# A change to a kernel

A Trainium2 kernel in Tile. Each change is traced through the code before it is run; then its result is given, and at the end why.

## The inputs

From the reference program:

~~~python
D_MODEL = 1024
BATCH = 1
SEQ = 512
DEPTH = 2
N_MIXERS = 2
CHUNK = 64
RMS_EPS = 1e-6
RWKV_HEAD = 64
RWKV_HEADS = D_MODEL // RWKV_HEAD
DECAY_LORA = max(32, int(round(1.8 * D_MODEL ** 0.5 / 32)) * 32)
A_LORA = max(32, int(round(1.8 * D_MODEL ** 0.5 / 32)) * 32)
GATE_LORA = max(32, int(round(0.6 * D_MODEL ** 0.8 / 32)) * 32)
GN_EPS = 64e-5
N_SHIFT_MIX = 6
SGU_BLOCK = 128
D_SGU = D_MODEL
SGU_GROUPS = 8
SGU_GROUP_DIM = D_SGU // SGU_GROUPS
LN_EPS = 1e-5
D_FF = -(-8 * D_MODEL // (3 * 256)) * 256
N_A = (DEPTH + 1) // N_MIXERS + (0 if N_MIXERS == 2 else 0)
N_B = DEPTH // N_MIXERS
kernel_name = "rwkv7_sgu_interleaved_sandwich_trunk"
_drawn_inputs = setup_inputs
def setup_inputs(seed: int = 0) -> dict:
    key = jax.random.key(seed)
    ks = jax.random.split(key, 32)
    D = D_MODEL
    nrm = lambda k, shape, scale: jax.random.normal(k, shape, jnp.float32) * scale
    return {
        "x": nrm(ks[0], (BATCH, SEQ, D), 1.0),
        "norm_gains": 1.0 + nrm(ks[1], (DEPTH, 4, D), 0.1),
        "rwkv_mix": jax.random.uniform(ks[2], (N_A, N_SHIFT_MIX, D), jnp.float32),
        "rwkv_w_rkv": nrm(ks[3], (N_A, 3, D, D), D ** -0.5),
        "rwkv_w0": jax.random.uniform(ks[4], (N_A, D), jnp.float32, -6.5, -1.5),
        "rwkv_w1": nrm(ks[5], (N_A, D, DECAY_LORA), D ** -0.5),
        "rwkv_w2": nrm(ks[6], (N_A, DECAY_LORA, D), 0.5 * DECAY_LORA ** -0.5),
        "rwkv_a0": nrm(ks[7], (N_A, D), 0.1),
        "rwkv_a1": nrm(ks[8], (N_A, D, A_LORA), D ** -0.5),
        "rwkv_a2": nrm(ks[9], (N_A, A_LORA, D), 0.5 * A_LORA ** -0.5),
        "rwkv_g1": nrm(ks[10], (N_A, D, GATE_LORA), D ** -0.5),
        "rwkv_g2": nrm(ks[11], (N_A, GATE_LORA, D), GATE_LORA ** -0.5),
        "rwkv_k_k": 0.85 + nrm(ks[12], (N_A, D), 0.05),
        "rwkv_k_a": 1.0 + nrm(ks[13], (N_A, D), 0.05),
        "rwkv_r_k": -0.04 + nrm(ks[14], (N_A, RWKV_HEADS, RWKV_HEAD), 0.02),
        "rwkv_gn_w": 1.0 + nrm(ks[15], (N_A, D), 0.1),
        "rwkv_gn_b": nrm(ks[16], (N_A, D), 0.02),
        "rwkv_w_o": nrm(ks[17], (N_A, D, D), D ** -0.5),
        "sgu_w_in": nrm(ks[18], (N_B, D, 2 * D_SGU), D ** -0.5),
        "sgu_b_in": nrm(ks[19], (N_B, 2 * D_SGU), 0.02),
        "sgu_ln_w": 1.0 + nrm(ks[20], (N_B, D_SGU), 0.1),
        "sgu_ln_b": nrm(ks[21], (N_B, D_SGU), 0.02),
        "sgu_ws": nrm(ks[22], (N_B, SGU_GROUPS, SGU_BLOCK, SGU_BLOCK), SGU_BLOCK ** -0.5),
        "sgu_bs": 1.0 + nrm(ks[23], (N_B, SGU_GROUPS, SGU_BLOCK), 0.1),
        "sgu_w_out": nrm(ks[24], (N_B, D_SGU, D), D_SGU ** -0.5),
        "ffn_w_gate": nrm(ks[25], (DEPTH, D, D_FF), D ** -0.5),
        "ffn_w_up": nrm(ks[26], (DEPTH, D, D_FF), D ** -0.5),
        "ffn_w_down": nrm(ks[27], (DEPTH, D_FF, D), D_FF ** -0.5),
    }
def setup_inputs(seed=0):
    import zlib
    import numpy as np
    out = dict(_drawn_inputs(seed))
    spreads = {}
    factors = {'rwkv_w1': 3.001,
     'rwkv_w2': 2.974,
     'rwkv_gn_b': 2.967,
     'sgu_b_in': 4.129,
     'sgu_ln_b': 7.808}
    for name, (base, spread) in spreads.items():
        noise = np.random.default_rng([zlib.crc32(name.encode()), seed]).standard_normal(out[name].shape)
        drawn = base * np.exp(spread * noise) if base else spread * noise
        out[name] = __import__('jax').numpy.asarray(drawn.astype(out[name].dtype))
    for name, factor in factors.items():
        out[name] = (out[name] * factor).astype(out[name].dtype)
    return out
~~~

## The kernel

This version passes the check below. Parts that the changes do not touch are left out, as marked.

~~~python
from contextlib import ExitStack
import concourse.bass as bass
import concourse.tile as tile
from concourse import mybir
from concourse.masks import make_identity
F32 = mybir.dt.float32
F32R = mybir.dt.float32r
I32 = mybir.dt.int32
AF = mybir.ActivationFunctionType
ALU = mybir.AluOpType
P = 128
T = 512
D = 1024
KT = D // P
TT = T // P
H2 = 8
C = 64
NC = T // C
DFF = 2816
NJ = DFF // P
RMS_EPS = 1e-6
GN_EPS = 64e-5
LN_EPS = 1e-5
LN_HALF = -0.6931471805599453
BANKS_RWKV = dict(pa=(0,), pl=(1, 2), pt=(3, 4), pb=(5, 6), pe=(0, 7, 3, 4), us=(0,), yp=(7,), mp=(5,), pf=(6,),
                  h0=(1, 3, 5, 7), h1=(2, 4, 0, 6), tr=(1, 2))
BANKS = dict(pa=(3, 4, 0, 7), pb=(1, 2, 5, 6), h0=(1, 2, 5, 6), h1=(3, 4, 0, 7), tr=(1, 2, 5, 6))
SLOTS = 17
E2 = 7
PLAN = "P0 E0 P1 P2 E1 P3 I0 E2 E3 X0 F0 B0 V0 F1 V1 B1 S0 I1 F2 V2 S1 B2 N0 V3 F3 N1 S2 B3 N2 S3 N3".split()
XV = "xxxeeees"
XSLOTS = 13
LAG = 2
DECAY = 0.5 * 0.6065306597126334
class Norm:
    def __init__(self, trunk, col):
        self.k, self.col = trunk, col
        self.hT, self.xts, self.y = [], [], []
# ... lines 39 to 51 left out
    def finish(self):
        k = self.k
        junk = k.sm.tile([P, D], F32, name="hn", tag="hn", bufs=2)
        for xt in self.xts:
            s = [k.sumsq(xt[:, c:c + 512], junk[:, c:c + 512]) for c in (0, 512)]
            y = k.sm.tile([P, 1], F32, name="y2", tag="y2", bufs=8)
            self.y.append(k.rsqrt1(s[1], k.part(s[0], 1.0 / D, RMS_EPS), 1.0 / D, y))
    def row(self):
        k, nc = self.k, self.k.nc
        t = k.sm.tile([P, D], F32, name="hn", tag="hn", bufs=2)
        yb, dg = t[:, 0:T], t[:, T:2 * T]
        pt = k.bank("tr", "yb")
        for tt in range(TT):
            nc.gpsimd.tensor_scalar(dg[:, tt * P:(tt + 1) * P], k.ident, self.y[tt][:, 0:1], None, op0=ALU.mult)
        nc.tensor.matmul(pt, k.ones, dg, start=True, stop=True)
        nc.scalar.copy(yb, pt)
        return yb
class Trunk:
    def __init__(self, ctx, tc, ins, out):
# ... lines 71 to 75 left out
        self.const = ep(tc.tile_pool(name="const", bufs=1))
        self.wp = ep(tc.tile_pool(name="wp", bufs=2))
        self.xp = ep(tc.tile_pool(name="xp", bufs=TT))
        self.f0p = ep(tc.tile_pool(name="f0p", bufs=2))
        self.gp = ep(tc.tile_pool(name="gp", bufs=2))
        self.sm = ep(tc.tile_pool(name="sm", bufs=4))
        self.sp = ep(tc.tile_pool(name="sp", bufs=1))
        self.wx, self.nw = None, 0
        self.side = nc.vector
        self.ps = ep(tc.tile_pool(name="ps", bufs=1, space=bass.MemoryType.PSUM))
        self.tags, self.turn = BANKS_RWKV, {}
        self.ident = self.const.tile([P, P], F32, name="ident")
        make_identity(nc, self.ident)
        self.ones = self.const.tile([P, P], F32, name="ones")
        nc.gpsimd.memset(self.ones, 1.0)
        nc.scalar.activation(self.small("rr"), self.ones[:, 0:1], AF.Sqrt)
    def bank(self, tag, name):
        use = self.tags[tag]
        n = self.turn.get(use, 0)
        self.turn[use] = n + 1
        return self.ps.tile([P, 512], F32, name=name, tag=f"b{use[n % len(use)]}", bufs=1)
    def pa(self, name="pa"):
        return self.bank("pa", name)
    def pb(self, name="pb"):
        return self.bank("pb", name)
    def accs(self, half):
        return [self.bank("h1" if half else "h0", "acc") for _ in range(TT)]
    def slot(self, shape, dt, name, tag="s"):
        if tag == "x":
            return self.sx.tile(shape, dt, name=name, tag="x", bufs=XSLOTS)
        return self.sp.tile(shape, dt, name=name, tag="s", bufs=SLOTS)
    def split(self, hi, lo, src):
        self.nc.scalar.copy(hi, src)
        self.nc.vector.tensor_tensor(lo, src, hi.bitcast(F32), op=ALU.subtract)
    def weight(self, src, pool=False, spare=None):
        nc = self.nc
        shape = [P] + list(src.shape[1:])
        raw = self.wp.tile(shape, F32, name="wraw", tag="wraw", bufs=2)
# ... lines 114 to 118 left out
        else:
            hi = wp.tile(shape, F32R, name="whi", tag="whi", bufs=2)
            lo = wp.tile(shape, F32R, name="wlo", tag="wlo", bufs=2)
# ... lines 122 to 127 left out
    def mm3(self, out, lhs, rhs, start, stop):
        mm = self.nc.tensor.matmul
        mm(out, lhs[0], rhs[0], start=start, stop=False)
        mm(out, lhs[0], rhs[1], start=False, stop=False)
        mm(out, lhs[1], rhs[0], start=False, stop=stop)
    def rsqrt(self, ss, n, scale, eps):
        nc, sm = self.nc, self.sm
        v = nc.vector
        a = sm.tile([P, n], F32, name="nr_a", tag="nr_a")
        v.tensor_scalar(a, ss, scale, eps, op0=ALU.mult, op1=ALU.add)
        h = sm.tile([P, n], I32, name="nr_h", tag="nr_h")
        v.tensor_scalar(h, a.bitcast(I32), 1, None, op0=ALU.arith_shift_right)
        y = sm.tile([P, n], F32, name="nr_y", tag="nr_y")
        v.tensor_scalar(y.bitcast(I32), h, -1.0, float(0x5F3759DF), op0=ALU.mult, op1=ALU.add)
        t = sm.tile([P, n], F32, name="nr_t", tag="nr_t")
        for _ in range(3):
# ... lines 144 to 147 left out
    def bcast_row(self, row):
        t = self.gp.tile([P, D], F32, name="gain", tag="gain", bufs=2)
        self.nc.gpsimd.dma_start(out=t, in_=row.partition_broadcast(P))
        return t
    def small(self, name):
        return self.sm.tile([P, 1], F32, name=name, tag=name, bufs=6 if name in ("rc", "rh") else 4)
    def sumsq(self, src, junk):
        s = self.small("ss")
        self.nc.scalar.activation(junk, src, AF.Square, accum_out=s)
        return s
    def part(self, s, scale, eps):
        g = self.side
        c, h = self.small("rc"), self.small("rh")
        g.tensor_scalar(c, s, scale, eps, op0=ALU.mult, op1=ALU.add)
        g.tensor_scalar(h, s, -0.5 * scale, -0.5 * eps, op0=ALU.mult, op1=ALU.add)
        return c, h
    def rsqrt1(self, s, part, scale, y=None):
        nc, v = self.nc, self.nc.vector
        c, h = part
        r, m, t = (self.small(n) for n in ("rr", "rm", "rt"))
        y = self.small("ry") if y is None else y
        nc.scalar.activation(r, s, AF.Sqrt, scale=scale, bias=c[:, 0:1])
        self.side.tensor_scalar(m, s, -0.5 * scale, h[:, 0:1], op0=ALU.mult, op1=ALU.add)
        v.reciprocal(r, r)
        v.scalar_tensor_tensor(t, r, m[:, 0:1], r, op0=ALU.mult, op1=ALU.mult)
        v.scalar_tensor_tensor(y, t, 1.5, r, op0=ALU.add, op1=ALU.mult)
        return y
    def rows_T(self, xt, bank):
        for q in range(2):
            pt = bank("ptr")
            for j in range(4):
                kt = q * 4 + j
                self.nc.tensor.transpose(pt[:, j * P:(j + 1) * P], xt[:, kt * P:(kt + 1) * P], self.ident)
            yield [(q * 4 + j, pt[:, j * P:(j + 1) * P]) for j in range(4)]
    def prenorm(self, col):
        return Norm(self, col)
    def start_x(self, xts, norm):
        for tt in range(TT):
            norm.step(tt, xts[tt])
        norm.finish()
    def out_proj(self, acts, wrows, nk, row, xts, store=None, tail=3, norm=None, spare=None):
# ... lines 189 to 195 left out
        def mms(half, k, tt, w):
            tok = slice(tt * P, (tt + 1) * P)
            hi, lo = acts(k)
            self.mm3(accs[half][tt], (hi[:, tok], lo[:, tok]), w, k == 0, k == nk - 1)
        def unit(half, u):
            own = spare if half and u < nu - late[1] else None
            hi, lo = self.weight(wrows(u)[:, :, cols[half]], spare=own)
            return [(2 * u + j, (hi[:, j, :], lo[:, j, :])) for j in range(2)]
        def first(half):
            accs[half] = self.accs(half)
            for u in range(nu - late[half]):
                for k, w in unit(half, u):
                    for tt in range(TT):
                        mms(half, k, tt, w)
        def post0(tt, junk):
            acc = accs[0][tt]
            s = self.sumsq(acc, junk)
            if tt % 2 == 0:
                f0.append(self.f0p.tile([P, 2, 512], F32, name="f0", tag="f0", bufs=2))
            v.tensor_tensor(f0[-1][:, tt % 2, :], acc, gain[:, cols[0]], op=ALU.mult)
            part.append(self.part(s, 1.0 / D, RMS_EPS))
            if tt == (0 if spare else TT - 1):
                nc.scalar.activation(junk[:, 0:1], part[tt][0], AF.Sqrt)
        def post1(tt, hn):
            acc, lo, hi = accs[1][tt], hn[:, 0:512], hn[:, 512:1024]
            s = self.sumsq(acc, lo)
            v.tensor_tensor(hi, acc, gain[:, cols[1]], op=ALU.mult)
            y = self.rsqrt1(s, part[tt], 1.0 / D)
            for f, c in ((f0[tt // 2][:, tt % 2, :], cols[0]), (hi, cols[1])):
                v.scalar_tensor_tensor(xts[tt][:, c], f, y[:, 0:1], xts[tt][:, c], op0=ALU.mult, op1=ALU.add)
                if store is not None and tt == TT - 1:
                    nc.sync.dma_start(out=store[tt * P:(tt + 1) * P, c], in_=xts[tt][:, c])
            if store is not None and tt < TT - 1:
                nc.sync.dma_start(out=store[tt * P:(tt + 1) * P, :], in_=xts[tt])
        hn_tile = lambda: self.sm.tile([P, D], F32, name="hn", tag="hn", bufs=2)
# ... lines 231 to 250 left out
    def ffn(self, li, xts, norm, store=None, nxt=None):
# ... lines 252 to 258 left out
        def products(j, ws, acc, a, b):
            for w, ps in zip(ws, acc):
                for kt in range(KT):
                    self.mm3(ps[:, a:b], (w[0][:, kt, :], w[1][:, kt, :]), (hT[kt][:, 0, a:b], hT[kt][:, 1, a:b]),
                             kt == 0, kt == KT - 1)
        first = []
        for j in range(NJ):
# ... lines 266 to 275 left out
            sg = self.fp.tile([P, T], F32, name="sg", tag="sg", bufs=1)
# ... lines 277 to 285 left out
    def load_features(self):
# ... lines 287 to 294 left out
        for n, group in enumerate(groups):
            size = sum(cnt for _, _, cnt in group)
            rows = self.slot([P, D], F32, "frows")[0:size, 0:P]
            vecT = self.const.tile([P, size], F32, name=f"vecT{n}")
# ... lines 299 to 306 left out
        def turn(n):
            vecT, rows, size = turns[n]
            pt = self.bank("pl", "vt")
            nc.tensor.transpose(pt[:, 0:size], rows, self.ident[0:size, 0:size])
            nc.vector.tensor_copy(vecT, pt[:, 0:size])
        turn(0)
        self.features = lambda: turn(1)
    def rwkv(self, x0, nxt):
        nc, i, tc = self.nc, self.i, self.tc
        v, a, g = nc.vector, nc.scalar, nc.gpsimd
        mm = nc.tensor.matmul
        with ExitStack() as ctx:
            ep = ctx.enter_context
            rp = ep(tc.tile_pool(name="rp", bufs=1))
            dp = ep(tc.tile_pool(name="dp", bufs=1, space=bass.MemoryType.DRAM))
            Vd = dp.tile([T, D], F32, name="Vd")
            sa = [dp.tile([P, 2, NC, 2, C], F32, name="sa") for _ in range(4)]
            sb = [dp.tile([P, 2, NC, 2, C], F32, name="sb") for _ in range(4)]
            od = dp.tile([KT, P, T], F32, name="od")
            Td = [dp.tile([P, 16, C], F32, name="Td") for _ in range(4)]
            def e(name, shape=(P, T), dt=F32):
                return rp.tile(list(shape), dt, name=name, tag="e", bufs=2)
            def el(name, shape=(P, T), dt=F32):
                return rp.tile(list(shape), dt, name=name, tag="el", bufs=2)
            def e2(name, shape=(P, 2, T), dt=F32):
                return rp.tile(list(shape), dt, name=name, tag="e2", bufs=E2)
            def s4(name, shape, dt=F32):
                return self.slot(shape, dt, name)
            def xslot(name, shape, dt=F32):
                return self.xp.tile(shape, dt, name=name, tag="x", bufs=TT)
            def gslot(name, shape):
                return self.gp.tile(shape, F32, name=name, tag="gain", bufs=2)
            mk2 = rp.tile([P, 2, C], F32, name="mk2")
            g.memset(mk2, 1.0)
            for r in (0, 64):
                for j, op in ((0, ALU.is_gt), (1, ALU.is_ge)):
                    g.affine_select(out=mk2[r:r + 64, j, :], in_=mk2[r:r + 64, j, :], compare_op=op,
                                    fill=0.0, base=0, pattern=[[1, C]], channel_multiplier=-1)
            rmask = rp.tile([P, NC, C], mybir.dt.bfloat16, name="rmask")
            g.memset(rmask, 1.0)
            g.memset(rmask[:, :, 0:1], 0.0)
            bones = rp.tile([P, P], F32, name="bones")
# ... lines 349 to 351 left out
            lnh = rp.tile([P, 1], F32, name="lnh")
            g.memset(lnh, LN_HALF)
            hsel = rp.tile([P, 2], F32, name="hsel")
# ... lines 355 to 357 left out
            id32 = rp.tile([P, 32], F32, name="id32")
# ... lines 359 to 361 left out
            LA = rp.tile([P, 2, 2, NC, 32], F32, name="LA")
            LB = rp.tile([P, 2, 2, NC, 32], F32, name="LB")
            f16 = rp.tile([P, 1], F32, name="f16")
# ... lines 365 to 388 left out
            halfb = rp.tile([P, 2, KT], F32, name="halfb")
            v.tensor_scalar(halfb[:, 0, :], self.vec["rwkv_w0"], 0.5, None, op0=ALU.mult)
            v.tensor_scalar(halfb[:, 1, :], self.vec["rwkv_a0"], -0.5, None, op0=ALU.mult)
            hka = rp.tile([P, 2, KT], F32, name="hka")
            v.tensor_scalar(hka[:, 0, :], self.vec["rwkv_k_a"], -1.0, None, op0=ALU.mult)
            v.tensor_scalar(hka[:, 1, :], self.vec["rwkv_k_a"], -1.0, 2.0, op0=ALU.mult, op1=ALU.add)
            nkk = rp.tile([P, KT], F32, name="nkk")
# ... lines 396 to 398 left out
            omix = rp.tile([P, 48], F32, name="omix")
# ... lines 400 to 403 left out
            def mixed(c, kt):
                t = e("xs")
                if xx:
                    v.scalar_tensor_tensor(t, xx[kt // 2][:, kt % 2, :], mixv(c, kt), hk(kt), op0=ALU.mult, op1=ALU.add)
                    return t
                a.activation(t, hk(kt), AF.Copy, scale=omixv(c, kt))
                v.scalar_tensor_tensor(t, hs(kt), mixv(c, kt), t, op0=ALU.mult, op1=ALU.add)
                return t
            def mixed_split(c, where):
                r = []
                for kt in range(KT):
                    t = mixed(c, kt)
                    new = dict(x=xslot, s=s4, e=e2)[where[kt]]
                    s = new("xsp", [P, 2, T], F32R)
                    self.split(s[:, 0, :], s[:, 1, :], t)
                    r.append(s)
                return r
# ... lines 421 to 440 left out
            hid = rp.tile([P, 2, T], F32R, name="hid", tag="hid", bufs=1)
            self.split(hid[:, 0, :], hid[:, 1, :], hf)
            def feat_proj(w, xs, p):
                acc = self.bank("pl", "proj")
                hi, lo = self.weight(w.rearrange("(kt p) n -> p kt n", p=P)[:, :, p * P:(p + 1) * P])
                for kt in range(KT):
                    self.mm3(acc, (hi[:, kt, :], lo[:, kt, :]), (xs[kt][:, 0, :], xs[kt][:, 1, :]), kt == 0, kt == KT - 1)
                return acc
            def kr_proj(b):
                o = []
                for w, xs, n in ((wrkv[1], xk, "k"), (wrkv[0], xr, "r")):
                    t = e2(n)
                    for q in q2:
                        a.copy(t[:, q, :], feat_proj(w, xs, 2 * b + q))
                    o.append(t)
                return o
            sg = rp.tile([P, 2, T], F32R, name="sg")
            sgb = rp.tile([96, T], F32R, name="sgb")
# ... lines 459 to 487 left out
            def v_proj(xs, qts):
                for qt in qts:
                    cols = slice(qt * 256, qt * 256 + 256)
                    acc = [self.pb("v") for _ in range(2)]
                    for u in range(2):
                        hi, lo = self.weight(wrkv[2].rearrange("(u j p) n -> u p j n", p=P, j=4)[u][:, :, cols])
                        for j in range(4):
                            kt = 4 * u + j
                            for tt in range(TT):
                                tok = slice(tt * P, (tt + 1) * P)
                                self.mm3(acc[tt // 2][:, (tt % 2) * 256:(tt % 2) * 256 + 256],
                                         (xs[kt][:, 0, tok], xs[kt][:, 1, tok]), (hi[:, j, :], lo[:, j, :]),
                                         kt == 0 and tt % 2 == 0, kt == KT - 1 and tt % 2 == 1)
                    for n in range(2):
                        t = e("vev")
                        a.copy(t, acc[n])
                        nc.sync.dma_start(out=Vd.rearrange("(n j p) f -> n p j f", p=P, j=2)[n][:, :, cols],
                                          in_=t.rearrange("p (j f) -> p j f", j=2))
            fv = lambda n, p: self.vec[n][:, p:p + 1]
            def small_split(name, src_fn, b):
                raw = rp.tile([P, 2 * P], F32, name=name, tag="ss_raw", bufs=1)
                src_fn(raw, slice(b * 2 * P, (b + 1) * 2 * P))
                hi = rp.tile([P, 2 * P], F32R, name=name + "h", tag="ss_hi", bufs=2)
                lo = rp.tile([P, 2 * P], F32R, name=name + "l", tag="ss_lo", bufs=2)
                self.split(hi, lo, raw)
                return hi, lo
            def load_wa2(raw, cs):
                nc.sync.dma_start(out=raw[0:64], in_=i["rwkv_w2"][0][:, cs])
                nc.sync.dma_start(out=raw[64:128], in_=i["rwkv_a2"][0][:, cs])
            def load_g2(raw, cs):
                nc.sync.dma_start(out=raw, in_=i["rwkv_g2"][0][0:P, cs])
# ... lines 519 to 521 left out
            def early(b, k, r):
                with tc.high_priority():
                    wh, wl = small_split("wa2", load_wa2, b)
                    pc = rp.tile([P, 2, NC], F32, name="pc", tag="pc", bufs=4)
                    pr = lambda q: 2 * b + q
                    fcs = lambda q: slice(q * P, (q + 1) * P)
                    tw, ta = (self.f0p.tile([P, 2, T], F32, name=n, tag="f0", bufs=2) for n in ("tw", "ta"))
# ... lines 529 to 580 left out
                    for q in q2:
                        v.scalar_tensor_tensor(ta[:, q, :], r[:, q, :], fv("rwkv_r_k", pr(q)), kp[:, q, :], op0=ALU.mult, op1=ALU.mult)
                        for c in range(NC):
                            tt, par = c // 2, c % 2
                            mm(bps[par * 64:par * 64 + 64, (tt * 2 + q) * 2:(tt * 2 + q) * 2 + 2], ta[:, q, c * C:(c + 1) * C],
                               hsel, start=True, stop=True)
                    BN = rp.tile([P, TT, 2, 2], F32, name="bn", tag="bn", bufs=4)
                    v.tensor_copy(BN.rearrange("p t q h -> p (t q h)"), bps[:, 0:16])
                    v.tensor_tensor(sv(r), sv(r), Ppf[:, :, 1:C + 1], op=ALU.mult)
                    v.tensor_tensor(flat(kp), flat(kp), flat(Pi), op=ALU.mult)
                    for n, t in enumerate((ma, r)):
                        nc.sync.dma_start(out=sa[b][:, :, :, n, :].rearrange("p q c t -> p (q c) t"), in_=sv(t))
                    for hd in range(2):
                        for n, t in ((hd, kk), (1 - hd, kp)):
                            nc.sync.dma_start(out=sb[b][head[hd], :, :, n, :].rearrange("p q c t -> p (q c) t"), in_=sv(t)[head[hd]])
                    return dict(pc=pc, BN=BN)
            def front(b, o):
                MV, ST, BX = {}, {}, {}
                for hh in range(2):
                    st = ST[hh] = e2("ST", (P, 2, 4, 2, C))
                    nc.sync.dma_start(out=st.rearrange("p q c n t -> p q (c n t)"),
                                      in_=sb[b][:, :, 4 * hh:4 * hh + 4].rearrange("p q c n t -> p q (c n t)"))
                    for q in q2:
                        mv = MV[hh, q] = s4("MV", [P, 4, 2, 2, C])
                        for hd in range(2):
                            g.memset(mv[head[1 - hd], :, :, hd], 0.0)
                            nc.sync.dma_start(out=mv[head[hd], :, :, hd].rearrange("p c n t -> p (c n) t"),
                                              in_=sa[b][head[hd], q, 4 * hh:4 * hh + 4].rearrange("p c n t -> p (c n) t"))
                for hh, q in units:
                    st, mv = ST[hh][:, q], MV[hh, q]
                    bx = BX[hh, q] = s4("BX", [P, 4, 4, C])
                    for hd in range(2):
                        g.tensor_copy(bx[head[hd], 2 + hd], self.ident[head[hd], head[hd]].unsqueeze(1).broadcast_to([64, 4, C]))
                    for hd in range(2):
                        rows, other = head[hd], head[1 - hd]
                        lm = self.bank("pl", "lm")
                        for cc in range(4):
                            mm(lm[:, cc * P:(cc + 1) * P], st[:, cc].rearrange("p n t -> p (n t)"), mv[:, cc, :, hd, :], start=True, stop=True)
                        lv = lm.rearrange("p (c a t) -> p c a t", c=4, a=2)
                        v.tensor_tensor(mv[other, :, :, hd], lv[other],
                                        mk2[other].unsqueeze(1).broadcast_to([64, 4, 2, C]), op=ALU.mult)
                        a.copy(bx[rows, 1], lv[rows, :, 1, :])
                    v.tensor_tensor(bx[:, 1], bx[:, 1], mk2[:, 1:2, :].broadcast_to([P, 4, C]), op=ALU.mult)
                    sf = st.rearrange("p c n t -> p c (n t)")
                    pt = self.bank("pl", "bkt")
                    for cc in range(4):
                        nc.tensor.transpose(pt[:, cc * P:(cc + 1) * P], sf[:, cc], self.ident)
                    pv = pt.rearrange("p (c h f) -> p c h f", c=4, h=2)
                    for hd in range(2):
                        rows, other = head[hd], head[1 - hd]
                        a.copy(bx[rows, 0], pv[rows, :, hd])
                        a.copy(bx[other, 2 + hd], pv[other, :, hd])
                o.update(MV=MV, BX=BX)
            def inverses(n):
                Dm = self.sm.tile([P, 2, 528], F32, name="hn", tag="hn", bufs=2)
                g.memset(full(Dm), 0.0)
                g.memset(Dm.rearrange("p b r -> p (b r)")[:, 0:1024:33], 1.0)
                LX = e2("LX", (P, 2, 528))
                LAu, LBu = (t.rearrange("p b q c t -> p (b q c) t") for t in (LA, LB))
                v.transpose(full(LX), LAu.rearrange("p u t -> p t u"))
                a.activation(LAu[:, :, 16:32], LAu[:, :, 16:32], AF.Copy, scale=f16[:, 0:1])
                g.memset(LAu[:, :, 0:16], 0.0)
                LXd, Dmd = diag(LX), diag(Dm)
                for j in range(15):
                    m = 15 - j
                    tm = rp.tile([P, 2, 64], F32, name="tm", tag="tm", bufs=1)
                    tv = tm[:, :, 0:m * (j + 1)].rearrange("p b (i c) -> p b i c", c=j + 1)
                    v.tensor_tensor(tv, LXd[:, :, j + 1:16, j:j + 1].broadcast_to([P, 2, m, j + 1]),
                                    Dmd[:, :, j:j + 1, 0:j + 1].broadcast_to([P, 2, m, j + 1]), op=ALU.mult)
                    v.tensor_tensor(Dmd[:, :, j + 1:16, 0:j + 1], Dmd[:, :, j + 1:16, 0:j + 1], tv, op=ALU.add)
                Dn = self.sm.tile([P, 32, 32], F32, name="hn", tag="hn", bufs=2)
                Dt = e2("Dt", (P, 32, 32))
                v.transpose(Dn.rearrange("p u s -> p s u"), full(Dm).rearrange("p t s -> p s t"))
                v.transpose(Dt.rearrange("p u t -> p t u"), full(Dm))
                for b in (0, 1):
                    merge(2 * n + b, *(t[:, 16 * b:16 * b + 16] for t in (LAu, LBu, Dn, Dt)))
            def merge(b, LAu, LBu, Dn, Dt):
# ... lines 658 to 678 left out
                for z, hd, x in quarters:
                    (a.copy if x else v.tensor_copy)(Tt[z:z + 32, :, 32 * x:32 * x + 32],
                                                     Tp[z:z + 32, :].rearrange("p (u t) -> p u t", t=32))
                Q2p = self.bank("pt", "Q2p")
                for u in range(16):
                    for z in (0, 64):
                        mm(Q2p[z + 32:z + 64, u * 32:(u + 1) * 32], LBu[z:z + 32, u, :], Dn2[z:z + 32, u, :], start=True, stop=True)
                Q2 = el("Q2", (P, 16, 32))
                a.copy(Q2[32:64].rearrange("p u s -> p (u s)"), Q2p[32:64, :])
                v.tensor_copy(Q2[96:128].rearrange("p u s -> p (u s)"), Q2p[96:128, :])
                T2p = self.bank("pt", "T2p")
                for u in range(16):
                    for z in (0, 64):
                        mm(T2p[z:z + 32, u * 32:(u + 1) * 32], Q2[z + 32:z + 64, u, :], Tt[z + 32:z + 64, u, 32:64], start=True, stop=True)
                for z, cp in ((0, a.copy), (64, v.tensor_copy)):
                    cp(Tt[z:z + 32, :, 32:64], T2p[z:z + 32, :].rearrange("p (u t) -> p u t", t=32))
                nc.sync.dma_start(out=Td[b], in_=Tt)
            def back(b, o):
                MV, BX = o["MV"], o["BX"]
                Tt = s4("Tt", [P, 16, C])
                nc.sync.dma_start(out=Tt, in_=Td[b])
                MVt = {}
                for hh in range(2):
                    mt = gslot("MVt", [P, 2, 4, P])
                    for q in q2:
                        pt = self.bank("pl", "mvt")
                        for cc in range(4):
                            nc.tensor.transpose(pt[:, cc * P:(cc + 1) * P], MV[hh, q][:, cc, 0].rearrange("p h t -> p (h t)"),
                                                self.ident)
                        MVt[hh, q] = mt[:, q]
                        a.copy(mt[:, q].rearrange("p c f -> p (c f)"), pt)
                for hh, q in units:
                    mp, mt, mv, bx = self.bank("mp" if b else "pt", "mp"), MVt[hh, q], MV[hh, q], BX[hh, q]
                    for cc in range(4):
                        for rows in head:
                            mm(mp[rows, cc * P:(cc + 1) * P], Tt[rows, q * NC + 4 * hh + cc, :], mt[rows, cc, :], start=True, stop=True)
                    a.copy(mt.rearrange("p c f -> p (c f)"), mp)
                    for hd in range(2):
                        rows, other = head[hd], head[1 - hd]
                        gh = self.bank("pt", "gh")
                        for cc in range(4):
                            mm(gh[:, cc * P:(cc + 1) * P], mt[rows, cc, :], bx[rows, 0:2, cc, :], start=True, stop=True)
                        gv = gh.rearrange("p (c a t) -> p a c t", c=4, a=2)
                        v.tensor_tensor(mv[:, :, 0, hd], gv[:, 0], bx[:, 2 + hd], op=ALU.add)
                        v.tensor_tensor(mv[:, :, 1, hd], gv[:, 1], mv[:, :, 1, hd], op=ALU.add)
            def scan(b, o, then=None):
                MV, pc = o["MV"], o["pc"]
                Y = xslot("Y", [P, TT, 2, P])
                def new_su(c):
                    su = rp.tile([P, 2, 2, C], F32, name="su", tag="su", bufs=4)
                    vv = Vd[c * C:(c + 1) * C, 2 * b * P:2 * b * P + 2 * P].rearrange("t (q h v) -> t q h v", q=2, h=2)
                    for hd in range(2):
                        nc.sync.dma_start(out=su[64 * (1 - hd):64 * (1 - hd) + 64, :, hd, :], in_=vv[:, :, hd, :])
                        if c == 0:
                            g.memset(su[64 * hd:64 * hd + 64, :, hd, :], 0.0)
                    return su
                su = new_su(0)
                for c in range(NC):
                    hh, cc = c // 4, c % 4
                    tt, par = c // 2, c % 2
                    if c < NC - 1:
                        nsu = new_su(c + 1)
                        us = self.bank("us", "us")
                        for q in q2:
                            for hd in range(2):
                                rows = slice(64 * hd, 64 * hd + 64)
                                mm(us[rows, q * C:(q + 1) * C], MV[hh, q][:, cc, 0, hd, :], su[:, q, hd, :], start=True, stop=True)
                        v.tensor_tensor(nsu[0:64, :, 0, :], us[0:64, 0:2 * C].rearrange("p (q v) -> p q v", q=2),
                                        pc[0:64, :, c:c + 1].broadcast_to([64, 2, C]), op=ALU.mult)
                        for q in q2:
                            a.activation(nsu[64:128, q, 1, :], us[64:128, q * C:(q + 1) * C], AF.Copy,
                                         scale=pc[64:128, q, c:c + 1])
                    if par == 0:
                        yp = self.bank("yp", "Yp")
                    yr = slice(64 * par, 64 * par + 64)
                    for q in q2:
                        for hd in range(2):
                            yc = slice(q * P + hd * C, q * P + hd * C + C)
                            mm(yp[yr, yc], MV[hh, q][:, cc, 1, hd, :], su[:, q, hd, :], start=True, stop=True)
                    if par == 1:
                        a.copy(Y[:, tt].rearrange("p q f -> p (q f)"), yp[:, 0:2 * P])
                    if c < NC - 1:
                        su = nsu
                    if then and c == NC // 2 - 1:
                        then(Y)
                return Y
            def group_norm(Y, tts):
# ... lines 766 to 769 left out
                mu = self.sm.tile([P, n4], F32, name="mu", tag="mu", bufs=2)
# ... lines 771 to 773 left out
                sq = self.sm.tile([P, n4, C], F32, name="hn", tag="hn", bufs=2)
                a.activation(sq.rearrange("p q v -> p (q v)"), yf, AF.Square)
                va = self.sm.tile([P, n4], F32, name="va", tag="va", bufs=2)
                v.tensor_reduce(va, sq, axis=mybir.AxisListType.X, op=ALU.add)
                rs = self.rsqrt(va, n4, 1.0 / 64, GN_EPS)
                v.tensor_tensor(y4, y4, rs.unsqueeze(2).broadcast_to([P, n4, C]), op=ALU.mult)
            def bonus(b, o):
                fs = slice(b * 2 * P, (b + 1) * 2 * P)
                Vn = self.sm.tile([P, TT, 2, 2, C], F32, name="hn", tag="hn", bufs=2)
                nc.sync.dma_start(out=Vn.rearrange("p t q h v -> p t (q h v)"),
                                  in_=Vd.rearrange("(t p) f -> p t f", p=P)[:, :, fs])
                obs = []
                for q in range(2):
                    v.tensor_tensor(Vn[:, :, q], Vn[:, :, q], o["BN"][:, :, q].unsqueeze(3).broadcast_to([P, TT, 2, C]), op=ALU.mult)
                    vt = self.bank("pf", "vt")
                    for tt in range(TT):
                        nc.tensor.transpose(vt[:, tt * P:(tt + 1) * P], Vn[:, tt, q].rearrange("p h v -> p (h v)"), self.ident)
                    ob = e("ob")
                    a.activation(ob, vt, AF.Identity, bias=fv("rwkv_gn_b", 2 * b + q))
                    obs.append(ob)
                return obs
            def gate_weights(b):
                fs = slice(b * 2 * P, (b + 1) * 2 * P)
                gh, gl = small_split("g2", load_g2, b)
                raw = rp.tile([96, 2 * P], F32, name="g2r", tag="ss_raw", bufs=1)
                for r in (0, 32, 64):
                    nc.sync.dma_start(out=raw[r:r + 32], in_=i["rwkv_g2"][0][P:160, fs])
                gx = rp.tile([96, 2 * P], F32R, name="g2x", tag="g2x", bufs=1)
                a.copy(gx, raw)
                v.tensor_tensor(gx[32:64], raw[32:64], gx[32:64].bitcast(F32), op=ALU.subtract)
                return gh, gl, gx
            def gated(b, Y, q, ob, w, tts):
                tok = slice(tts[0] * P, (tts[-1] + 1) * P)
                n = len(tts) * P
                gh, gl, gx = w
                fc = slice(q * P, (q + 1) * P)
                yt = self.bank("pf", "yt")
                for j, tt in enumerate(tts):
                    nc.tensor.transpose(yt[:, j * P:(j + 1) * P], Y[:, tt, q, :], self.ident)
                v.scalar_tensor_tensor(ob[:, tok], yt[:, 0:n], fv("rwkv_gn_w", 2 * b + q), ob[:, tok], op0=ALU.mult, op1=ALU.add)
                gps = self.bank("pf", "gate")
                self.mm3(gps[:, 0:n], (gh[:, fc], gl[:, fc]), (sg[:, 0, tok], sg[:, 1, tok]), True, False)
                mm(gps[:, 0:n], gx[:, fc], sgb[:, tok], start=False, stop=True)
                v.tensor_tensor(ob[:, tok], gps[:, 0:n], ob[:, tok], op=ALU.mult)
            def finish(b, o, Y):
                tts = (0, 1, 2, 3)
                group_norm(Y, tts)
                w = gate_weights(b)
                for q, ob in enumerate(bonus(b, o)):
                    gated(b, Y, q, ob, w, tts)
                    nc.sync.dma_start(out=od[2 * b + q], in_=ob)
            OB, GW = [], []
            def finish_half(b, o, Y, tts):
                group_norm(Y, tts)
                for q, ob in enumerate(OB):
                    gated(b, Y, q, ob, GW[0], tts)
# ... lines 830 to 832 left out
            for n in PLAN:
                f, b = n[0], int(n[1])
                if f == "P":
# ... lines 836 to 838 left out
                    kr[b] = kr_proj(b)
                elif f == "E":
                    ops[b] = early(b, *kr[b])
                elif f == "X":
                    xs = mixed_split(2, XV)
                elif f == "V":
                    v_proj(xs, [b])
                elif f == "I":
                    inverses(b)
                elif f == "F":
                    front(b, ops[b])
                elif f == "B":
                    back(b, ops[b])
                elif f == "S":
                    if b == 3:
                        GW.append(gate_weights(b))
                        OB.extend(bonus(b, ops[b]))
                    Y[b] = scan(b, ops[b], (lambda y: finish_half(b, ops[b], y, (0, 1))) if b == 3 else None)
                elif b == 3:
                    finish_half(b, ops[b], Y[b], (2, 3))
                else:
                    finish(b, ops[b], Y[b])
            oT = {}
            def acts(k):
                if k not in oT:
                    if k < 6 and k % 2 == 0:
                        oraw = s4("oraw", [P, 2, T])
                        nc.sync.dma_start(out=oraw, in_=od[k:k + 2].rearrange("q p t -> p q t"))
                        oT["raw"] = [oraw[:, 0, :], oraw[:, 1, :]]
                    oT[k] = s4("oT", [P, 2, T], F32R)
                    src = OB[k - 6] if k >= 6 else oT["raw"][k % 2]
                    for tok in (slice(0, 256), slice(256, 512)) if k >= 6 else (slice(0, 512),):
                        self.split(oT[k][:, 0, tok], oT[k][:, 1, tok], src[:, tok])
                return oT[k][:, 0, :], oT[k][:, 1, :]
            xts = [self.xp.tile([P, D], F32, name="x", tag="x", bufs=TT) for _ in range(TT)]
# ... lines 874 to 879 left out
    def sgu(self, xts, norm, nxt):
        nc, i = self.nc, self.i
        v, a, g = nc.vector, nc.scalar, nc.gpsimd
        mm = nc.tensor.matmul
# ... lines 884 to 896 left out
        sums = [[], []]
        for half in range(2):
# ... lines 899 to 909 left out
            for tt in range(TT):
                v.scalar_tensor_tensor(vt[tt][:, hc], acc[tt], norm.y[tt][:, 0:1], bv[:, hc], op0=ALU.mult, op1=ALU.add)
                s = self.sm.tile([P, 1], F32, name="vs", tag="vs", bufs=8)
# ... lines 913 to 915 left out
        for tt in range(TT):
            mu = self.sm.tile([P, 2], F32, name="lmu", tag="lmu")
            v.tensor_tensor(mu[:, 0:1], sums[0][tt], sums[1][tt], op=ALU.add)
            v.tensor_scalar(mu[:, 1:2], mu[:, 0:1], -1.0 / D, None, op0=ALU.mult)
            junk = self.sm.tile([P, D], F32, name="hn", tag="hn", bufs=2)
# ... lines 921 to 937 left out
        for m in range(8):
# ... lines 939 to 941 left out
            t = self.fp.tile([P, T], F32, name="sg", tag="sg", bufs=1)
# ... lines 943 to 950 left out
def build(tc, ins, out, only=None):
    with ExitStack() as ctx:
        k = Trunk(ctx, tc, ins, out)
        nc = tc.nc
        xts = [k.xp.tile([P, D], F32, name="x", tag="x", bufs=TT) for t in range(TT)]
# ... lines 956 to 959 left out
        if only in (None, "rwkv"):
            xts, norm = k.rwkv(xts, only is None)
        if only != "rwkv":
            k.tags = BANKS
            k.fp = ctx.enter_context(tc.tile_pool(name="fp", bufs=1))
            k.wx = ctx.enter_context(tc.tile_pool(name="wx", bufs=2))
            k.sx = ctx.enter_context(tc.tile_pool(name="sx", bufs=1))
        def begin(col, norm):
            if norm is None:
                norm = k.prenorm(col)
                k.start_x(xts, norm)
            return norm
        if only in (None, "ffn"):
# ... lines 973 to 975 left out
        if only in (None, "sgu"):
# ... lines 977 to 984 left out
_INS = ["x", "norm_gains", "rwkv_mix", "rwkv_w_rkv", "rwkv_w0", "rwkv_w1", "rwkv_w2", "rwkv_a0", "rwkv_a1", "rwkv_a2",
# ... lines 986 to 988 left out
_OUTS = [((1, 512, 1024), "float32")]
def kernel(**inputs):
# ... lines 991 to 995 left out
    for name in _INS:
        arr = np.ascontiguousarray(inputs[name])
        arrays[f"in_{name}_dram"] = arr
        ins[name] = nc.dram_tensor(f"in_{name}_dram", arr.shape, mybir.dt.from_np(arr.dtype), kind="ExternalInput").ap()
    outs = [nc.dram_tensor(f"out_{n}_dram", shape, mybir.dt.from_np(np.dtype(dt)), kind="ExternalOutput").ap()
# ... lines 1001 to 1006 left out
~~~

## The check

Each version is built for the chip and then run in the instruction-level simulator with its race detector on. The run must end, and the outputs must be finite and agree with the reference within bounds. A version can fail by a data race, a semaphore race, a deadlock, NaN or inf, wrong values, a read of memory that it has not written, or a refusal by the build. The simulator fills memory that was never written with NaN and refuses most reads of bytes that still belong to an earlier tile. Tile gives a tile its slot at its first write; tiles of one tag take their slots in the order in which the code first writes them, while other ready work may be reordered; a deadlock over slots is found when the kernel is built.

## Change 1, to the kernel above

~~~diff
--- before.py
+++ after.py
@@ -27,8 +27,8 @@
 BANKS = dict(pa=(3, 4, 0, 7), pb=(1, 2, 5, 6), h0=(1, 2, 5, 6), h1=(3, 4, 0, 7), tr=(1, 2, 5, 6))
 SLOTS = 17
 E2 = 7
-PLAN = "P0 E0 P1 P2 E1 P3 I0 E2 E3 X0 F0 B0 V0 F1 V1 B1 S0 I1 F2 V2 S1 B2 N0 V3 F3 N1 S2 B3 N2 S3 N3".split()
-XV = "xxxeeees"
+PLAN = "P0 E0 P1 P2 E1 P3 I0 E2 E3 X0 O0 V0 O1 V1 S0 V2 O2 I1 S1 N0 V3 O3 S2 N1 N2 S3 N3".split()
+XV = "xxeeesss"
 XSLOTS = 13
 LAG = 2
 DECAY = 0.5 * 0.6065306597126334
@@ -342,6 +342,11 @@
                 for j, op in ((0, ALU.is_gt), (1, ALU.is_ge)):
                     g.affine_select(out=mk2[r:r + 64, j, :], in_=mk2[r:r + 64, j, :], compare_op=op,
                                     fill=0.0, base=0, pattern=[[1, C]], channel_multiplier=-1)
+            mkl = rp.tile([P, C], F32, name="mkl")
+            g.memset(mkl, 1.0)
+            for r in (0, 64):
+                g.affine_select(out=mkl[r:r + 64], in_=mkl[r:r + 64], compare_op=ALU.is_gt, fill=0.0, base=0, pattern=[[-1, C]],
+                                channel_multiplier=1)
             rmask = rp.tile([P, NC, C], mybir.dt.bfloat16, name="rmask")
             g.memset(rmask, 1.0)
             g.memset(rmask[:, :, 0:1], 0.0)
@@ -594,43 +599,6 @@
                         for n, t in ((hd, kk), (1 - hd, kp)):
                             nc.sync.dma_start(out=sb[b][head[hd], :, :, n, :].rearrange("p q c t -> p (q c) t"), in_=sv(t)[head[hd]])
                     return dict(pc=pc, BN=BN)
-            def front(b, o):
-                MV, ST, BX = {}, {}, {}
-                for hh in range(2):
-                    st = ST[hh] = e2("ST", (P, 2, 4, 2, C))
-                    nc.sync.dma_start(out=st.rearrange("p q c n t -> p q (c n t)"),
-                                      in_=sb[b][:, :, 4 * hh:4 * hh + 4].rearrange("p q c n t -> p q (c n t)"))
-                    for q in q2:
-                        mv = MV[hh, q] = s4("MV", [P, 4, 2, 2, C])
-                        for hd in range(2):
-                            g.memset(mv[head[1 - hd], :, :, hd], 0.0)
-                            nc.sync.dma_start(out=mv[head[hd], :, :, hd].rearrange("p c n t -> p (c n) t"),
-                                              in_=sa[b][head[hd], q, 4 * hh:4 * hh + 4].rearrange("p c n t -> p (c n) t"))
-                for hh, q in units:
-                    st, mv = ST[hh][:, q], MV[hh, q]
-                    bx = BX[hh, q] = s4("BX", [P, 4, 4, C])
-                    for hd in range(2):
-                        g.tensor_copy(bx[head[hd], 2 + hd], self.ident[head[hd], head[hd]].unsqueeze(1).broadcast_to([64, 4, C]))
-                    for hd in range(2):
-                        rows, other = head[hd], head[1 - hd]
-                        lm = self.bank("pl", "lm")
-                        for cc in range(4):
-                            mm(lm[:, cc * P:(cc + 1) * P], st[:, cc].rearrange("p n t -> p (n t)"), mv[:, cc, :, hd, :], start=True, stop=True)
-                        lv = lm.rearrange("p (c a t) -> p c a t", c=4, a=2)
-                        v.tensor_tensor(mv[other, :, :, hd], lv[other],
-                                        mk2[other].unsqueeze(1).broadcast_to([64, 4, 2, C]), op=ALU.mult)
-                        a.copy(bx[rows, 1], lv[rows, :, 1, :])
-                    v.tensor_tensor(bx[:, 1], bx[:, 1], mk2[:, 1:2, :].broadcast_to([P, 4, C]), op=ALU.mult)
-                    sf = st.rearrange("p c n t -> p c (n t)")
-                    pt = self.bank("pl", "bkt")
-                    for cc in range(4):
-                        nc.tensor.transpose(pt[:, cc * P:(cc + 1) * P], sf[:, cc], self.ident)
-                    pv = pt.rearrange("p (c h f) -> p c h f", c=4, h=2)
-                    for hd in range(2):
-                        rows, other = head[hd], head[1 - hd]
-                        a.copy(bx[rows, 0], pv[rows, :, hd])
-                        a.copy(bx[other, 2 + hd], pv[other, :, hd])
-                o.update(MV=MV, BX=BX)
             def inverses(n):
                 Dm = self.sm.tile([P, 2, 528], F32, name="hn", tag="hn", bufs=2)
                 g.memset(full(Dm), 0.0)
@@ -693,34 +661,63 @@
                 for z, cp in ((0, a.copy), (64, v.tensor_copy)):
                     cp(Tt[z:z + 32, :, 32:64], T2p[z:z + 32, :].rearrange("p (u t) -> p u t", t=32))
                 nc.sync.dma_start(out=Td[b], in_=Tt)
-            def back(b, o):
-                MV, BX = o["MV"], o["BX"]
+            def operands(b, o):
                 Tt = s4("Tt", [P, 16, C])
                 nc.sync.dma_start(out=Tt, in_=Td[b])
-                MVt = {}
+                MV = o["MV"] = {}
+                idh = [self.ident[h, h] for h in head]
                 for hh in range(2):
-                    mt = gslot("MVt", [P, 2, 4, P])
+                    ar, st = (e2(n, (P, 2, 4, 2, C)) for n in ("ar", "st"))
+                    for t, src in ((ar, sa), (st, sb)):
+                        nc.sync.dma_start(out=t.rearrange("p q c n t -> p q (c n t)"),
+                                          in_=src[b][:, :, 4 * hh:4 * hh + 4].rearrange("p q c n t -> p q (c n t)"))
                     for q in q2:
-                        pt = self.bank("pl", "mvt")
+                        mv = MV[hh, q] = s4("MV", [P, 4, 2, 2, C])
+                        mts = gslot("MVt", [P, 2, 4, 2, C])
+                        mo, mt = mts[:, 0].rearrange("p c x t -> p x c t", x=2), mts[:, 1]
+                        W = s4("W", [P, 3, 4, C])
+                        R = self.bank("pl", "R")
                         for cc in range(4):
-                            nc.tensor.transpose(pt[:, cc * P:(cc + 1) * P], MV[hh, q][:, cc, 0].rearrange("p h t -> p (h t)"),
-                                                self.ident)
-                        MVt[hh, q] = mt[:, q]
-                        a.copy(mt[:, q].rearrange("p c f -> p (c f)"), pt)
-                for hh, q in units:
-                    mp, mt, mv, bx = self.bank("mp" if b else "pt", "mp"), MVt[hh, q], MV[hh, q], BX[hh, q]
-                    for cc in range(4):
-                        for rows in head:
-                            mm(mp[rows, cc * P:(cc + 1) * P], Tt[rows, q * NC + 4 * hh + cc, :], mt[rows, cc, :], start=True, stop=True)
-                    a.copy(mt.rearrange("p c f -> p (c f)"), mp)
-                    for hd in range(2):
-                        rows, other = head[hd], head[1 - hd]
-                        gh = self.bank("pt", "gh")
+                            for h in range(2):
+                                mm(R[:, (h * 4 + cc) * C:(h * 4 + cc + 1) * C], st[head[h], q, cc].rearrange("p n t -> p (n t)"),
+                                   ar[head[h], q, cc, 1, :], start=True, stop=True)
+                        v.tensor_tensor(W[:, 1:3].rearrange("p h c t -> p (h c) t"), R.rearrange("p (u t) -> p u t", t=C),
+                                        mk2[:, 1:2, :].broadcast_to([P, 8, C]), op=ALU.mult)
+                        A = self.bank("pl", "A").rearrange("p (x c t) -> p x c t", x=2, c=4)
                         for cc in range(4):
-                            mm(gh[:, cc * P:(cc + 1) * P], mt[rows, cc, :], bx[rows, 0:2, cc, :], start=True, stop=True)
-                        gv = gh.rearrange("p (c a t) -> p a c t", c=4, a=2)
-                        v.tensor_tensor(mv[:, :, 0, hd], gv[:, 0], bx[:, 2 + hd], op=ALU.add)
-                        v.tensor_tensor(mv[:, :, 1, hd], gv[:, 1], mv[:, :, 1, hd], op=ALU.add)
+                            for h in range(2):
+                                mm(A[head[h], 1, cc, :], ar[head[h], q, cc, 0, :], st[head[h], q, cc, 1 - h, :], start=True, stop=True)
+                            for h in range(2):
+                                mm(A[head[h], 0, cc, :], ar[head[h], q, cc, 0, :], idh[h], start=True, stop=True)
+                        v.tensor_tensor(mo[:, 1], A[:, 1], mkl.unsqueeze(1).broadcast_to([P, 4, C]), op=ALU.mult)
+                        a.copy(mo[:, 0], A[:, 0])
+                        B = self.bank("pl", "bT")
+                        for cc in range(4):
+                            for h in range(2):
+                                mm(B[head[h], cc * C:(cc + 1) * C], st[head[h], q, cc, h, :], idh[h], start=True, stop=True)
+                        a.copy(W[:, 0].rearrange("p c t -> p (c t)"), B[:, 0:4 * C])
+                        mp = self.bank("mp" if b else "pt", "mp").rearrange("p (c x t) -> p c x t", c=4, x=2)
+                        for cc in range(4):
+                            for x in range(2):
+                                for h in range(2):
+                                    mm(mp[head[h], cc, h if x == 0 else 1 - h, :], Tt[head[h], q * NC + 4 * hh + cc, :], mo[head[h], x, cc, :],
+                                       start=True, stop=True)
+                        a.copy(mt.rearrange("p c x t -> p (c x t)"), mp.rearrange("p c x t -> p (c x t)"))
+                        G = [self.bank("pt", "G").rearrange("p (c x t) -> p c x t", c=4, x=2) for _ in range(2)]
+                        for cc in range(4):
+                            for h in range(2):
+                                mm(G[h][:, cc], mt[head[h], cc].rearrange("p x t -> p (x t)"), W[head[h], 0:2 + h:1 + h, cc, :],
+                                   start=True, stop=False)
+                            for h in range(2):
+                                mm(G[h][head[h], cc, 0, :], idh[h], idh[h], start=False, stop=False)
+                            for h in range(2):
+                                mm(G[h][head[1 - h], cc, 0, :], st[head[h], q, cc, 1 - h, :], idh[h], start=False, stop=False)
+                            for h in range(2):
+                                mm(G[h][head[h], cc, 1, :], idh[h], ar[head[h], q, cc, 1, :], start=False, stop=False)
+                            for h in range(2):
+                                mm(G[h][head[1 - h], cc, 1, :], idh[1 - h], W[head[1 - h], 1 + h, cc, :], start=False, stop=True)
+                        for h, cp in ((0, a.copy), (1, v.tensor_copy)):
+                            cp(mv[:, :, :, h], G[h])
             def scan(b, o, then=None):
                 MV, pc = o["MV"], o["pc"]
                 Y = xslot("Y", [P, TT, 2, P])
@@ -788,7 +785,7 @@
                     vt = self.bank("pf", "vt")
                     for tt in range(TT):
                         nc.tensor.transpose(vt[:, tt * P:(tt + 1) * P], Vn[:, tt, q].rearrange("p h v -> p (h v)"), self.ident)
-                    ob = e("ob")
+                    ob = (el if b == 3 else e)("ob")
                     a.activation(ob, vt, AF.Identity, bias=fv("rwkv_gn_b", 2 * b + q))
                     obs.append(ob)
                 return obs
@@ -798,7 +795,7 @@
                 raw = rp.tile([96, 2 * P], F32, name="g2r", tag="ss_raw", bufs=1)
                 for r in (0, 32, 64):
                     nc.sync.dma_start(out=raw[r:r + 32], in_=i["rwkv_g2"][0][P:160, fs])
-                gx = rp.tile([96, 2 * P], F32R, name="g2x", tag="g2x", bufs=1)
+                gx = rp.tile([96, 2 * P], F32R, name="g2x", tag="g2x", bufs=2)
                 a.copy(gx, raw)
                 v.tensor_tensor(gx[32:64], raw[32:64], gx[32:64].bitcast(F32), op=ALU.subtract)
                 return gh, gl, gx
@@ -845,10 +842,8 @@
                     v_proj(xs, [b])
                 elif f == "I":
                     inverses(b)
-                elif f == "F":
-                    front(b, ops[b])
-                elif f == "B":
-                    back(b, ops[b])
+                elif f == "O":
+                    operands(b, ops[b])
                 elif f == "S":
                     if b == 3:
                         GW.append(gate_weights(b))
~~~

### Trace

**1. The hunks.**
- `PLAN` and `XV`: F and B entries become O entries, and their positions move. `XV` goes from 3 x, 4 e, 1 s to 2 x, 3 e, 3 s (tags `x`, `e2`, `s`).
- `mkl`: new `[P, 64]` constant, 256 bytes per partition, memset plus two `affine_select`.
- `front` removed: its loads of `sa`/`sb`, the `BX` tiles and the `pl` banks go.
- `back` becomes `operands`: reads `Td[b]`, `sa[b]`, `sb[b]`; uses tags `s` (Tt, MV, W), `e2` (ar, st), `gain` (MVt); banks `pl` (1, 2), `pt` (3, 4), `mp` (5).
- `ob` takes tag `el` for b == 3. `g2x` goes to 2 buffers (+1 KiB).
- Dispatch: `"O"` calls `operands`.

**2. New mask.** `mkl[r:r+64]` keeps p - t > 0, with p counted from 0 in each half: strictly lower. `mk2[:, 0]` keeps t - p > 0, strictly upper. The product `ar^T st` has row t of `ar` and column of `st`, which is the transpose of the old `lm`, so strictly lower is the matching mask. Written by gpsimd before `mo[:, 1]` uses it under the same name. Closed.

**3. Shapes in `operands`.** `R` has 8 blocks of 64, index h*4+cc, so 512 columns. `W[:, 1:3]` flattens (h c) to 8, matching `mk2[:, 1:2, :].broadcast_to([P, 8, C])`. `W[head[h], 0:2 + h:1 + h, cc, :]` picks planes 0, 1 for h=0 and 0, 2 for h=1, so the rhs is [64, 2, 64] against `G[h][:, cc]`, [128, 2, 64]. `mts` is 2*4*2*64 = 1024 floats, the same size as the `gain` rows. `A` and `B` fit in one bank. GpSimd no longer copies operands here, and only ScalarE and VectorE read PSUM. Legal.

**4. Accumulation in `G`.** Does a `start=True` wipe an open sum? At cc=0, `G[0]` and `G[1]` start in two different banks, as two successive `pt` turns always differ. Four further matmul pairs with `start=False` add into cc=0 columns. Only then does cc=1 issue `start=True`, which clears bits of finished columns and leaves their data. The last trip, cc=3, is the same. Each start covers all 128 partitions and both x blocks of its cc, so every later add finds its bits set. By the bits, the sums are sound.

For b=0 the `mp` bank is also in `pt`: mp, G0, G1 take 3, 4, 3 on the first trip and 4, 3, 4 on the next. G1 reuses mp's bank after `a.copy(mt..., mp...)`, which precedes the G matmuls that read `mt`. The bank reuse is closed.

**5. Row tiles.** Do matmuls of different row tiles share a bank × quadrant? `A`, `B` and `mp` write `head[h]` from operands at `head[h]`, so the two row tiles land in different quadrants. `R` is different:
`mm(R[:, (h * 4 + cc) * C:...], st[head[h], ...], ar[head[h], ...])`.
For cc=0, h=0 reads partitions 0–63 and writes all 128 partitions, columns 0–63. h=1 reads partitions 64–127 and writes all 128 partitions, columns 256–319, of the same bank. These are neighbours on TensorE. The Trainium skill's PSUM page states that TensorE writes from different row tiles of one tiling mode into one bank × quadrant collide, and queue order alone does not separate them. The removed `lm` used full K=128 operands, and the removed `gh` had a bank per `hd`, so neither had this. `G[h][head[1 - h], cc, 1, :]` from `idh[1 - h]` repeats it after the row-tile-h writes. This is a real hazard on the chip. Whether the check's detector models row tiles is not shown by the code.

**6. `PLAN` order against DRAM producers.** Trips:
- `P0 E0 P1 P2 E1 P3 I0 E2 E3`: `E` writes `sa[b]`, `sb[b]` for all four b. `inverses(0)` runs `merge(2 * n + b, ...)` for b in 0, 1, so it writes `Td[0]` and `Td[1]` by `nc.sync.dma_start(out=Td[b], in_=Tt)`.
- `O0`, `O1`: read `Td[0]`, `Td[1]`, both written.
- `S0 V2 O2 I1`: `operands(2)` executes `nc.sync.dma_start(out=Tt, in_=Td[2])`. Who has written `Td[2]`? Only `merge(2)`, called from `inverses(1)`, which is `I1`, one entry later.
- `O3` comes after `I1`, so `Td[3]` is written.

Could another writer exist? `Td` is created as a fresh DRAM tile list, and in the printed code its sole write is at the end of `merge`. Omitted `merge` lines write for their own b and run only when called. In the earlier `PLAN`, `I1` stands before `B2`. Could Tile reorder the write ahead? It derives dependencies from the order of tracing: a read followed by a write is write-after-read, so `merge(2)` must wait for the load rather than feed it. The load has no producer on any schedule, and `Td[2]` is a tile read before its first write.

**7. Effect of step 6.** All 16 blocks of `Tt` for b=2 come from unwritten bytes. They would pass through the `mp` matmul to `mt`, `G`, `MV` and `scan(2)`. The load itself is already a read of never-written memory; NaN in later tiles is downstream.

**8. `LA`/`LB`.** `E2`, `E3` fill them after `I0`, and `I1` still comes before any later E. No loss from moving `I1`.

**9. Slots.** Tag `s`, 17: at O2, xs 3, MV0 4 (if S0 is still running), MV1 4, MV2 4, Tt 1, W 1 = 17. That is no more than SLOTS, and S0 does not depend on O2, so it can release MV0. After V3, xs frees 3. Tag `e2`, 7: xs 3, then ar and st for hh=0 and 1 make 7. LX and Dt at I1 wait for O2's tiles, whose readers precede them. Tag `x`, 4: xs 2 + Y0 + Y1 = 4 at S1. `gain`, 2: each `mts` is released within its trip. Closed.

**10. `ob` and `g2x`.** `OB` for b=3 lives in the two `el` buffers until `acts(6)` and `acts(7)`. The other printed `el` user is `Q2` in `merge`, and both merge rounds precede S3. GW holds one `g2x` for b=3; a second buffer lets N2's `gate_weights` and S3's coexist. In this plan N2 precedes S3, so no cycle arises.

**11. Weighing.** Two faults were found. The `Td[2]` load ahead of `I1` is certain on every schedule and involves memory with no writer. The row-tile sharing of `R` (and the last `G` pair) occurs earlier in program order, but is reported only if the detector distinguishes row tiles. The forecast is a read of unwritten memory at O2's load of `Td[2]`, with a PSUM conflict as the main rival and NaN as the other.

Verdict before the run: it reads memory that it has not written, or goes out of bounds (chance of passing: 2 in 100).

### Result

The version failed with a data race.

~~~text
PsumBankConflict: PSUM bank conflict (core 0): PE WRITE(R_2234) and the earlier PE WRITE(R_2234) both use PSUM bank 0, partitions 0-31, and nothing orders them: the earlier instruction is PE instruction #1315 and engine PE is only synchronized with PE instructions through #1218. PSUM collision: two Tensor Engine matmuls from different row tiles (stationary operands at SBUF partitions 0 and 64, tiling mode 64x128) write the same PSUM bank quadrant (partitions 0-127 and 0-127) without ordering. The PE array runs different row tiles of one tiling mode concurrently; on trn2 this is NRT error 1004 (PSUM_COLLISION) at 4 or more fp32 columns per matmul and silently wrong sums at 1-2 columns.
Prior Instruction I-2235 :  PE Matmult wait:S[DMAHW3_49]>=176 out=[dt.float32@R_2234_set:[[512, 128], [1, 64]]] in=[dt.float32@ar_2227_set+64:[[1024, 64], [1, 64]], dt.float32@st_2228_set:[[1024, 64], [1, 128]]] start_tensor_calc=True stop_tensor_calc=True tile_size=(64, 128) tile_position=(0, 0) 
Current Instruction I-2236 :  PE Matmult out=[dt.float32@R_2234_set+256:[[512, 128], [1, 64]]] in=[dt.float32@ar_2227_set+65600:[[1024, 64], [1, 64]], dt.float32@st_2228_set+65536:[[1024, 64], [1, 128]]] start_tensor_calc=True stop_tensor_calc=True tile_size=(64, 128) tile_position=(64, 0) 
~~~

## Trying a fix

Step 5 found it: I-2235 and I-2236 are `R`'s first h=0 and h=1 matmuls, row tiles 0 and 64, both writing partitions 0-127 of bank 0 unordered. Each half needs its own bank. `G`'s final pair repeats this; step 6's `Td[2]` load needs `I1` before `O2`.

~~~diff
--- before.py
+++ after.py
@@ -28,5 +28,5 @@
 SLOTS = 17
 E2 = 7
-PLAN = "P0 E0 P1 P2 E1 P3 I0 E2 E3 X0 O0 V0 O1 V1 S0 V2 O2 I1 S1 N0 V3 O3 S2 N1 N2 S3 N3".split()
+PLAN = "P0 E0 P1 P2 E1 P3 I0 E2 E3 X0 O0 V0 O1 V1 S0 V2 I1 O2 S1 N0 V3 O3 S2 N1 N2 S3 N3".split()
 XV = "xxeeesss"
 XSLOTS = 13
@@ -677,11 +677,12 @@
                         mo, mt = mts[:, 0].rearrange("p c x t -> p x c t", x=2), mts[:, 1]
                         W = s4("W", [P, 3, 4, C])
-                        R = self.bank("pl", "R")
+                        R = [self.bank("pl", "R") for _ in range(2)]
                         for cc in range(4):
                             for h in range(2):
-                                mm(R[:, (h * 4 + cc) * C:(h * 4 + cc + 1) * C], st[head[h], q, cc].rearrange("p n t -> p (n t)"),
+                                mm(R[h][:, cc * C:(cc + 1) * C], st[head[h], q, cc].rearrange("p n t -> p (n t)"),
                                    ar[head[h], q, cc, 1, :], start=True, stop=True)
-                        v.tensor_tensor(W[:, 1:3].rearrange("p h c t -> p (h c) t"), R.rearrange("p (u t) -> p u t", t=C),
-                                        mk2[:, 1:2, :].broadcast_to([P, 8, C]), op=ALU.mult)
+                        for h in range(2):
+                            v.tensor_tensor(W[:, 1 + h], R[h][:, 0:4 * C].rearrange("p (c t) -> p c t", t=C),
+                                            mk2[:, 1:2, :].broadcast_to([P, 4, C]), op=ALU.mult)
                         A = self.bank("pl", "A").rearrange("p (x c t) -> p x c t", x=2, c=4)
                         for cc in range(4):
@@ -714,9 +715,9 @@
                                 mm(G[h][head[1 - h], cc, 0, :], st[head[h], q, cc, 1 - h, :], idh[h], start=False, stop=False)
                             for h in range(2):
-                                mm(G[h][head[h], cc, 1, :], idh[h], ar[head[h], q, cc, 1, :], start=False, stop=False)
-                            for h in range(2):
-                                mm(G[h][head[1 - h], cc, 1, :], idh[1 - h], W[head[1 - h], 1 + h, cc, :], start=False, stop=True)
+                                mm(G[h][:, cc, 1, :], self.ident[head[h], :], ar[head[h], q, cc, 1, :], start=False, stop=True)
                         for h, cp in ((0, a.copy), (1, v.tensor_copy)):
                             cp(mv[:, :, :, h], G[h])
+                            other = head[1 - h]
+                            v.tensor_tensor(mv[other, :, 1, h], mv[other, :, 1, h], W[other, 1 + h], op=ALU.add)
             def scan(b, o, then=None):
                 MV, pc = o["MV"], o["pc"]
~~~

Each `R[h]` and each `G[h]` now receives only row tile h; VectorE adds the missing `W` term in SBUF on equal partitions, and the widened identity adds zeros to the other half. `I1` writes `Td[2]` before `O2` loads it. The `pl` tag draws four banks per trip, all emptied in order. The left-out part of `merge` might want slots in the new order, and accuracy is untested; both weigh less than the closed faults. Chance of passing: 83 in 100.

The patched version passed the check.

The run confirms that the three mends pass together; it was made in the simulator, not on a chip, and tested none alone. The patch cures the fault by giving each row tile its own bank. The try said that each half needs its own bank; that is one cure, and an ordering between the two writes would be another. `R` now takes two `pl` turns, so `A` waits for `R[0]`'s bank, and the last `G` add moves to VectorE. The forecast's caution over `merge` rests on left-out lines.

## Why change 1 failed

The deciding rule is in the message and in the Trainium skill's PSUM page: TensorE writes from different row tiles of one tiling mode into one bank × quadrant collide, even at disjoint columns, and software must order them. The error was measured at 4 or more fp32 columns and each `R` matmul writes 64, so the hazard is one for the chip as well. Before the change, `lm` used all 128 partitions as one row tile, and `gh` took a bank per `hd`.

The second fault rests on another rule: a load of a DRAM tile needs a producer traced before it. A write traced later waits for the read instead of feeding it, so `I1` has to stand before `O2`. No run reported this fault, or the `G` conflict, by itself.

The trace in hindsight. Step 5 found the very pair, but left open whether the check models row tiles, and step 11 ranked it below the `Td[2]` load. The PSUM page calls this a hardware error, and the check runs with a race detector, so the hazard deserved a higher rank. `O0` stands before `O2` in `PLAN`, and `R` is written on the first trip of each `operands` call, so the collision also comes first in program order.

The second fault, of step 6, holds in the printed code. It was not reported, since the check stopped first. The patched version has `I1 O2`, so it is gone there.

Step 4's banks "3, 4, 3" assume that the `pt` turn starts even. `merge` also takes `pt` banks, partly perhaps in omitted lines, so only the alternation is established.

To carry over. When matmuls of one tiling mode use different row tiles, as two K=64 halves on partitions 0-63 and 64-127 do, check that they never write the same PSUM bank × quadrant without ordering, even at disjoint columns. Rank such a pair by where it first comes in program order.
